# A change to a kernel

A Trainium2 kernel in Tile. Each change is traced through the code before it is run; then its result is given, and at the end why.

## The inputs

From the reference program:

~~~python
D_MODEL = 1024
BATCH = 1
SEQ = 512
DEPTH = 1
RET_HEADS = 8
RET_DK = 64
RET_DV = 128
DN_HEADS = 8
DN_DK = 128
DN_DV = 128
CHUNK = 128
SHORT_CONV = 4
FFN_CONV = 3
D_FF = 2816
ROPE_BASE = 10000.0
EPS = 1e-6
GN_EPS = 1e-5
RET_QK = RET_HEADS * RET_DK
RET_V = RET_HEADS * RET_DV
DN_QK = DN_HEADS * DN_DK
DN_V = DN_HEADS * DN_DV
SPLITS = (RET_QK, RET_QK, RET_V, RET_V, DN_QK, DN_QK, DN_V, DN_V, DN_HEADS, DN_HEADS, D_MODEL, D_MODEL)
D_IN = sum(SPLITS)
DN_CONV_CH = 2 * DN_QK + DN_V
kernel_name = "retention_gated_deltanet_convffn_hybrid"
_drawn_inputs = setup_inputs
def setup_inputs(seed: int = 0) -> dict:
    key = jax.random.key(seed)
    ks = jax.random.split(key, 20)
    f32 = jnp.float32
    nrm = lambda k, shape, s: jax.random.normal(k, shape, f32) * s
    dt = jnp.exp(jax.random.uniform(ks[6], (DEPTH, DN_HEADS), f32, np.log(1e-3), np.log(1e-1)))
    return {
        "x": jax.random.normal(ks[0], (BATCH, SEQ, D_MODEL), f32),
        "g_mix": 1.0 + nrm(ks[1], (DEPTH, D_MODEL), 0.05),
        "w_in": nrm(ks[2], (DEPTH, D_MODEL, D_IN), D_MODEL ** -0.5),
        "ret_norm_g": 1.0 + nrm(ks[3], (DEPTH, RET_V), 0.05),
        "dn_conv_w": nrm(ks[4], (DEPTH, SHORT_CONV, DN_CONV_CH), SHORT_CONV ** -0.5),
        "dn_a_log": jnp.log(jax.random.uniform(ks[5], (DEPTH, DN_HEADS), f32, 1.0, 16.0)),
        "dn_dt_bias": dt + jnp.log(-jnp.expm1(-dt)),
        "dn_norm_g": 1.0 + nrm(ks[7], (DEPTH, DN_DV), 0.05),
        "w_ret_br": nrm(ks[8], (DEPTH, RET_V, D_MODEL), RET_V ** -0.5),
        "w_dn_br": nrm(ks[9], (DEPTH, DN_V, D_MODEL), DN_V ** -0.5),
        "w_o": nrm(ks[10], (DEPTH, D_MODEL, D_MODEL), D_MODEL ** -0.5),
        "g_ffn": 1.0 + nrm(ks[11], (DEPTH, D_MODEL), 0.05),
        "w_up": nrm(ks[12], (DEPTH, D_MODEL, 2 * D_FF), D_MODEL ** -0.5),
        "ffn_conv_w": nrm(ks[13], (DEPTH, FFN_CONV, 2 * D_FF), FFN_CONV ** -0.5),
        "ffn_conv_b": nrm(ks[14], (DEPTH, 2 * D_FF), 0.01),
        "w_down": nrm(ks[15], (DEPTH, D_FF, D_MODEL), D_FF ** -0.5),
        "g_final": 1.0 + nrm(ks[16], (D_MODEL,), 0.05),
    }
def setup_inputs(seed=0):
    import zlib
    import numpy as np
    out = dict(_drawn_inputs(seed))
    spreads = {}
    factors = {'ret_norm_g': 3.634, 'dn_norm_g': 3.374, 'ffn_conv_b': 8.0}
    for name, (base, spread) in spreads.items():
        noise = np.random.default_rng([zlib.crc32(name.encode()), seed]).standard_normal(out[name].shape)
        drawn = base * np.exp(spread * noise) if base else spread * noise
        out[name] = __import__('jax').numpy.asarray(drawn.astype(out[name].dtype))
    for name, factor in factors.items():
        out[name] = (out[name] * factor).astype(out[name].dtype)
    return out
~~~

## The kernel

This version passes the check below. Parts that the changes do not touch are left out, as marked.

~~~python
import heapq
import math
from contextlib import ExitStack
import numpy as np
import concourse.bacc as bacc
import concourse.bass as bass
import concourse.tile as tile
from concourse import bass_utils, mybir
F32 = mybir.dt.float32
F32R = mybir.dt.float32r
AF = mybir.ActivationFunctionType
ALU = mybir.AluOpType
# ... lines 13 to 15 left out
P = 128
T = 512
D = 1024
NT = T // P
KT = D // P
H = 8
# ... lines 22 to 29 left out
P_GM, P_BA, P_CW, P_RG, P_DG, P_FW, P_FB, P_GF, P_N = 0, 8, 136, 232, 240, 241, 373, 417, 425
C_ID, C_U, C_QD, C_VD, C_GC, C_RC, C_RS, C_N = 0, 128, 256, 768, 776, 780, 1036, 1292
NK = NF // 2
HK = KT // 2
OUT, DOWN = 4, 5
INNER = (HK, HK, HK, HK, HK, NK)
OUT_ORDER = (0, 5, 2, 3, 4, 1, 6)
PRODUCTS = (("w11", "B11"), ("w12", "B21"), ("s2", "T2"), ("s1", "T1"), ("s3", "T3"), ("s4", "B22"), ("w22", "T4"))
WD = {"w11": 0, "w12": 1, "w21": 2, "w22": 3}
SUMS = (("s1", "w21", "w22"), ("s3", "w11", "w21"), ("s2", "w11", "s1"), ("s4", "w12", "s2"))
# ... lines 40 to 61 left out
class Order:
    HOP = 0.3
    def __init__(self):
# ... lines 65 to 70 left out
        self.done = None
    def issue(self, engine, us, banks=()):
        at = self.clock if self.now is None else self.now
        at = max(at, self.free.get(engine, 0.0))
        for b in banks:
            at = max([at, *(t + self.HOP for e, t in self.banks.get(b, {}).items() if e != engine)])
        self.done = self.free[engine] = at + us
        for b in banks:
            self.banks.setdefault(b, {})[engine] = self.done
    def product(self, us):
        self.clock += us
        self.done = self.clock
    def spawn(self, gen, after=0.0):
        self.n += 1
        heapq.heappush(self.tasks, ((self.clock if self.now is None else self.now) + after, self.n, gen))
    def poll(self):
        while self.tasks and self.tasks[0][0] <= self.clock:
            at, _, gen = heapq.heappop(self.tasks)
            self.now, self.done = at, None
            try:
                more = next(gen) or 0.0
                at = (at if self.done is None else self.done + self.HOP) + more
# ... lines 93 to 97 left out
    def hold(self, cond):
        while not cond():
            self.clock = max(self.clock, self.tasks[0][0])
            self.poll()
TABLES = (AF.Exp, AF.Silu, AF.Sigmoid)
# ... lines 103 to 129 left out
            if self.name == "vec" and any(a.tensor.name == self.last for a in aps):
# ... lines 131 to 163 left out
def body(nc, tc, ctx, io):
    sp = nc.sync
    order = Order()
    spawn, poll, hold = order.spawn, order.poll, order.hold
    vec = Engine(order, "vec", nc.vector, vec_cost)
# ... lines 169 to 171 left out
    const = ctx.enter_context(tc.tile_pool(name="const", bufs=1))
    heap = ctx.enter_context(tc.tile_pool(name="heap", bufs=1))
    wp = ctx.enter_context(tc.tile_pool(name="wp", bufs=1))
# ... lines 175 to 178 left out
    small = mix.enter_context(tc.tile_pool(name="small", bufs=1))
    late = []
    HEAP, HEAP2, RAWB, WB = 63, 16, 4, 4
    def S(name, dt=F32):
        return heap.tile([P, T], dt, name=name, tag="s", bufs=HEAP)
    def S2(name, dt=F32):
        return late[0].tile([P, T], dt, name=name, tag="s2", bufs=HEAP2)
    def s4(name, n=4, bufs=16):
        return mini.tile([P, n], F32, name=name, tag=f"n{n}", bufs=bufs)
    def PS(name):
        return psp.tile([P, T], F32, name=name, tag="ps")
    def v3(ap, n=4):
        return ap.rearrange("p (n f) -> p n f", n=n)
    def bc(ap, f=P):
        return ap.unsqueeze(2).to_broadcast([ap.shape[0], ap.shape[1], f])
    def ck(n, f=P):
        return slice(n * f, (n + 1) * f)
    PW = 0.6
    raws, ready = {}, {}
    count = dict(fetch=0, split=0, take=0, plain=0)
    free = [1]
    def fetch():
        while count["fetch"] < len(BLOCKS) and free[0]:
            free[0] -= 1
            i = count["fetch"]
            count["fetch"] += 1
            b = BLOCKS[i]
            n = 512 * b[4] if b[0] == "q" else D
            raw = wp.tile([P, n], F32, name="wraw", tag="wraw", bufs=RAWB)
            if b[0] == "q":
                sp.dma_start(raw, quarter(b[1], b[2])[:, 1024 * b[3]:1024 * b[3] + n])
            else:
                sp.dma_start(raw, io["w"][count["plain"]])
                count["plain"] += 1
            raws[i] = raw
    sums = {(s, n): dram.tile([P, 512 * INNER[s] + 64], F32, name=f"{n}_{s}") for s in range(DOWN + 1) for n, _, _ in SUMS}
    def quarter(s, name):
# ... lines 216 to 218 left out
        return (io["wd"] if s == DOWN else io["wm"][s])[WD[name]]
    made = set()
    def presum(ss, parts):
        todo, late = [], []
        for s in ss:
            steps = [(s, name, i, q) for add in (1, 2) for name, *src in SUMS for i in range(parts) for q in (src[add - 1],)]
# ... lines 225 to 227 left out
        for s, name, i, q, add in todo + late:
# ... lines 229 to 234 left out
    def pace():
        tick = const.tile([P, 1], F32, name="tick", tag="tick", bufs=2)
        tock = const.tile([P, 1], F32, name="tock", tag="tock", bufs=2)
        act.copy(tick, ones[:, :1])
        pool.tensor_scalar(tock, tick, 1.0, None, ALU.mult)
    def presums(todo, *times):
        for start, end, n in times:
            for i in range(n):
                while order.clock < start + (end - start) * i / n:
# ... lines 244 to 248 left out
    def weights():
        i = count["split"]
        if i == len(BLOCKS):
            return
        count["split"] += 1
        while i not in raws:
            yield 0.3
        raw = raws.pop(i)
        n = raw.shape[1]
        hi = wp.tile([P, n], F32R, name="whi", tag="whi", bufs=WB)
        act.copy(hi, raw)
        yield
        if BLOCKS[i][1] == "w_up":
            end = order.clock + 6.0
            while order.free.get("vec", 0.0) > order.now + 0.8 and order.now < end:
                yield 0.3
        lo = wp.tile([P, n], F32R, name="wlo", tag="wlo", bufs=WB)
        vec.tensor_tensor(lo, raw, hi.bitcast(F32), ALU.subtract)
        yield
        ready[i] = (hi, lo)
        free[0] += 1
        fetch()
    def take(kind):
        i = count["take"]
        count["take"] += 1
        assert BLOCKS[i][0] == kind
        hold(lambda: i in ready)
        hi, lo = ready.pop(i)
        n = 8 if kind == "c" else hi.shape[1] // 512
        return v3(hi, n), v3(lo, n)
    def used():
        spawn(weights(), 0.1)
    def mm3(ps, whi, wlo, xhi, xlo, start, stop):
# ... lines 282 to 292 stand in the diff
        return ps
    def dense_c_halves(x, names, ready_half, order_=(0, 1)):
        ws, pss = [], [PS(n) for n in names]
        for hf in order_:
            c = ck(hf, 256)
            for i, ps in enumerate(pss):
                if hf == order_[0]:
                    ws.append(take("c"))
                for k in range(KT):
                    hold(lambda: ready_half(hf, k))
                    mm3(ps[:, c], ws[i][0][:, k], ws[i][1][:, k], x[0][k][:, c], x[1][k][:, c], k == 0, k == KT - 1)
                    poll()
# ... lines 305 to 307 left out
    def dense_r(pss, x, k0=0, nb=4, last=KT, done=None, groups=(range(NT),), tail=1):
        blocks = {}
        parts = [ps if isinstance(ps, list) else [(slice(0, T), ps)] for ps in pss]
        def block(i, ts, part=None):
            if i not in blocks:
                blocks[i] = take("r")
            whi, wlo = blocks[i]
            hold(lambda: all(x(k0 + 2 * i + kk, t) for t in ts for kk in range(2)))
            for t in ts:
                for kk in range(2):
                    k = k0 + 2 * i + kk
                    for c, ps in parts[t] if part is None else (part,):
                        mm3(ps, *x(k, t), whi[:, kk, c], wlo[:, kk, c], k == 0, k == last - 1)
                        poll()
        for ts in groups:
            for i in range(nb - tail):
                block(i, ts)
                if ts is groups[-1]:
                    used()
            for t in ts:
                for n, part in enumerate(parts[t]):
                    for i in range(nb - tail, nb):
                        block(i, (t,), part)
                        if ts is groups[-1] and t == ts[-1] and n == len(parts[t]) - 1:
                            used()
                    spawn(done(t, *part))
    def product(p, opnd, nk, accs, tail=0):
# ... lines 335 to 337 left out
        def block(i, t, c, ps, first):
# ... lines 339 to 341 left out
            for kk in range(whi.shape[1]):
                k = 2 * i + kk
                hold(lambda: opnd(name, k, t))
# ... lines 345 to 350 left out
        for i in range(nb - tail):
            for t in range(2):
                for c, ps, first, _ in accs[t]:
                    block(i, t, c, ps, first)
            used()
        for t in range(2):
            for n, (c, ps, first, then) in enumerate(accs[t]):
# ... lines 358 to 361 left out
                spawn(then, 0.1 if tail else 0.1 + 0.7 * t)
    def by_half(x):
        def get(name, k, t):
            return (name, k) in x and tuple(a[:, ck(t)] for a in x[name, k])
# ... lines 366 to 368 left out
    def combine(raw, k, nk, y, z):
        b11, b12 = halves(raw[k])
        b21, b22 = halves(raw[k + nk])
        (t3, t1), (t2, t4) = halves(y), halves(z)
        vec.tensor_tensor(t3, b22, b12, ALU.subtract)
        vec.scalar_tensor_tensor(t2, t3, -1.0, b11, ALU.mult, ALU.subtract)
        vec.tensor_tensor(t1, b11, b12, ALU.subtract)
        vec.scalar_tensor_tensor(t4, t2, -1.0, b21, ALU.mult, ALU.subtract)
    full = slice(0, T)
    cst = const.tile([P, 256], F32, name="cst")
    cst2 = small.tile([P, C_N - 256], F32, name="cst2")
    prm = const.tile([P, P_N], F32, name="prm")
    ident = cst[:, C_ID:C_ID + P]
    umask = cst[:, C_U:C_U + P]
    ones = const.tile([P, P], F32, name="ones")
    vec.memset(ones, 1.0)
    mhalf = const.tile([P, 4], F32, name="mhalf")
    vec.memset(mhalf, -0.5)
    def rsqrt(out, ms):
        pool.tensor_tensor(out, ms, mhalf[:, :out.shape[1]], ALU.pow)
    def load_rows(src, n, S=S):
        g = [S(f"{n}{i}") for i in range(2)]
        for i in range(2):
            sp.dma_start(g[i], src[ck(i, T)].partition_broadcast(P))
        return g
    def row_scale(ssq, out):
        r = s4("rs", 1)
# ... lines 396 to 398 left out
    def split(dst_hi, dst_lo, src, scale=None):
        if scale is None:
            act.copy(dst_hi, src)
            yield
            vec.tensor_tensor(dst_lo, src, dst_hi.bitcast(F32), ALU.subtract)
        else:
            act.activation(dst_hi, src, AF.Identity, scale=scale)
            yield
            vec.scalar_tensor_tensor(dst_lo, src, scale, dst_hi.bitcast(F32), ALU.mult, ALU.subtract)
        yield
    def transpose4(src, name):
        pt = PS(name)
        for n in range(NT):
            pe.transpose(pt[:, ck(n)], src[:, ck(n)], ident)
        return pt
    xv = io["x"].rearrange("(t p) d -> t p d", p=P)
# ... lines 415 to 468 stand in the diff
        yield
        diag = S("diag")
        vec.tensor_tensor(v3(diag), ident.unsqueeze(1).to_broadcast([P, NT, P]), bc(rr), ALU.mult)
        yield
        pss = PS("pss")
        pe.matmul(pss, ones, diag, start=True, stop=True)
        yield
        R = S("R")
# ... lines 477 to 492 stand in the diff
        free[0] += RAWB - 3
        fetch()
# ... lines 495 to 501 stand in the diff
    def first_split(i, n):
        c = ck(n, T)
        yield from split(first_w[i][0][:, c], first_w[i][1][:, c], first_raw[i][:, c])
        first_ready.add((i, n))
# ... lines 506 to 517 stand in the diff
        return const.tile([P, H, NT], F32, name=name)
    def flat(a):
        return a.rearrange("p h n -> p (h n)")
    beta, G, nG, eG, egl, ekd = (hn(n) for n in ("beta", "G", "nG", "eG", "egl", "ekd"))
    g_dram = dram.tile([32, P], F32, name="g_dram")
    e_dram = dram.tile([32, P], F32, name="e_dram")
    have = set()
    def decays(pba):
        while not scale:
            yield 0.3
        ba_c = S("ba_c")
        vec.tensor_tensor(ba_c[:32], pba[:32], scale[0][:32], ALU.mult)
        two = const.tile([32, 16], F32, name="two")
        vec.tensor_tensor(two, ident[:32, :16], ident[:32, 16:32], ALU.add)
        yield
        pbt = PS("pbt")
        for t in range(NT):
            pe.matmul(pbt[:, ck(t, 16)], ba_c[:32, ck(t)], two, start=True, stop=True)
        ba = const.tile([P, NT, 16], F32, name="ba")
        e = const.tile([P, NT, 16], F32, name="e")
        ea = const.tile([P, H], F32, name="ea")
        yield
        vec.tensor_copy(ba, pbt[:, :64].rearrange("p (t c) -> p t c", c=16))
        vec.tensor_tensor(ba[:, :, 8:], ba[:, :, 8:], dtb.unsqueeze(1).to_broadcast([P, NT, H]), ALU.add)
        vec.scalar_tensor_tensor(e, ba, -1.0, ba, ALU.mult, ALU.min)
        yield
        act.activation(e, e, AF.Exp)
        act.activation(ea, alog, AF.Exp)
# ... lines 546 to 557 left out
        vec.scalar_tensor_tensor(pl, ba[:, :, 8:], 0.0, pl, ALU.max, ALU.add)
        gneg = hn("gneg")
        vec.scalar_tensor_tensor(gneg.rearrange("p h n -> p n h"), pl, -1.0,
                                 ea.unsqueeze(1).to_broadcast([P, NT, H]), ALU.mult, ALU.mult)
        num, den = t48("num"), t48("den")
        vec.scalar_tensor_tensor(num, ba[:, :, :8], 0.0, e[:, :, :8], ALU.is_ge, ALU.max)
# ... lines 564 to 567 left out
        pg = PS("pg")
        pe.matmul(pg[:, :32], umask, flat(gneg), start=True, stop=True)
        pe.matmul(pg[:, 32:64], ones, flat(gneg), start=True, stop=True)
# ... lines 571 to 575 left out
        vec.tensor_tensor(ekd, gl, G, ALU.subtract)
# ... lines 577 to 581 left out
        pgt = PS("pgt")
# ... lines 583 to 585 left out
        gt = const.tile([32, 2 * P], F32, name="gt")
        vec.tensor_copy(gt, pgt[:32, :2 * P])
        sp.dma_start(g_dram, gt[:, :P])
        sp.dma_start(e_dram, gt[:, P:])
        have.add("G")
    em, egb = {}, {}
    def row_of(d, h):
        return d[4 * h:4 * h + 4, :].rearrange("n f -> (n f)").partition_broadcast(P)
    def decay_tiles(hs):
        while "G" not in have:
            yield 0.3
        for h in hs:
            while h >= GH and "o" not in heads[h - GH]["got"]:
# ... lines 599 to 601 left out
    def decay_tile(h):
        gb = S(f"gb{h}")
        sp.dma_start(gb, row_of(g_dram, h))
# ... lines 605 to 607 left out
        act.activation(gb, gb, AF.Exp, scale=-1.0)
        yield
        em[h] = gb
    def conv_silu(ps, ci, name):
        w = prm[:, P_CW + 4 * ci:P_CW + 4 * ci + 4]
        acc = S(name)
        act.activation(acc, ps, AF.Identity, scale=w[:, 3:4])
        yield
        for j in (2, 1, 0):
            s = 3 - j
            vec.scalar_tensor_tensor(acc[:, s:], ps[:, :T - s], w[:, j:j + 1], acc[:, s:], ALU.mult, ALU.add)
        yield
        act.activation(acc, acc, AF.Silu)
# ... lines 621 to 638 left out
    heads = [dict(h=h, got=set()) for h in range(H)]
    keys = [0]
    def k_front(hd, ps):
        h = hd["h"]
        kT = hd["kT"] = yield from conv_silu(ps, 8 + h, f"k{h}")
        while h >= GH and "o" not in heads[h - GH]["got"]:
# ... lines 645 to 648 left out
        pkk = PS("pkk")
# ... lines 650 to 654 left out
        ssk = s4("ssk")
        for n in range(NT):
            act.activation(A[:, ck(n)], pkt[:, ck(n)], AF.Square, accum_out=ssk[:, n:n + 1])
        while "G" not in have:
            yield 0.3
        for n in range(NT):
            act.activation(ktok[:, ck(n)], pkt[:, ck(n)], AF.Identity, scale=ekd[:, h, n:n + 1])
        yield -0.9
        vec.tensor_scalar(ssk, ssk, EPS, None, ALU.add)
        rk = s4("rk")
# ... lines 665 to 667 left out
        while h not in em:
# ... lines 669 to 677 left out
        pool.affine_select(v3(em[h]), v3(em[h]), [[0, NT], [1, P]], ALU.is_ge, 0.0, base=0, channel_multiplier=-1)
        hd["c1"], hd["c2"] = c1, c2
        yield
        for b in range(4):
            sp.dma_start(a_dram[h // GH][b, h % GH].rearrange("n i j -> i n j"), v3(A)[R32[b], :, R32[b]])
        hd["got"].add("k")
    def row_decay(h):
        gb = S(f"egb{h}")
        sp.dma_start(gb, row_of(e_dram, h))
        return gb
    def q_front(hd, ps):
        h = hd["h"]
        gb = row_decay(h) if "G" in have else None
        qT = hd["qT"] = yield from conv_silu(ps, h, f"q{h}")
# ... lines 692 to 694 left out
        ssq = s4("ssqq")
# ... lines 696 to 700 left out
        rq = s4("rq")
# ... lines 702 to 706 left out
        while "k" not in hd["got"]:
# ... lines 708 to 710 left out
        pqk = PS("pqk")
# ... lines 712 to 719 left out
    def v_front(hd, ps):
        vT = yield from conv_silu(ps, 16 + hd["h"], f"v{hd['h']}")
        while "k" not in hd["got"]:
# ... lines 723 to 727 left out
        for n in range(NT):
            act.activation(hd["vtok"][:, ck(n)], pvt[:, ck(n)], AF.Identity, scale=hd["c1"][:, n:n + 1])
        hd["got"].add("v")
    def solve(g):
        group = heads[g * GH:(g + 1) * GH]
        while not all("k" in hd["got"] for hd in group):
            yield 0.3
        while g > 0 and not all("o" in hd["got"] for hd in heads[(g - 1) * GH:g * GH]):
# ... lines 736 to 738 left out
        for i in range(2):
            sp.dma_start(sa[i][:NP], adv[:, :, ck(i, 16)])
# ... lines 741 to 745 left out
        for j in range(31):
            shp = [NP, j + 1, 31 - j]
            a = sa[j // 16][:NP, j + 1:, j % 16].unsqueeze(1).to_broadcast(shp)
            tv, xv_ = v3(tmp[:NP, :(j + 1) * (31 - j)], j + 1), xx[:NP, :j + 1, j + 1:]
            vec.tensor_tensor(tv, a, xx[:NP, :j + 1, j:j + 1].to_broadcast(shp), ALU.mult)
            vec.tensor_tensor(xv_, xv_, tv, ALU.subtract)
            yield
        sp.dma_start(x_dram[g].rearrange("b h n i j -> (b h n) (i j)"), xx[:NP].rearrange("p a b -> p (a b)"))
        for b in range(4):
            sp.dma_start(tt_all[R32[b], :, R32[b]], x_dram[g][b].rearrange("h n j i -> j (h n) i"))
        yield 13.5
        spawn(solve_up(group))
    def solve_up(group):
        tt, ta, R = tt_all, ta_all, R32
        A = [v3(hd["A"])[:, n] for hd in group for n in range(NT)]
        for b, c in ((0, 0), (1, 1), (2, 0)):
            vec.transpose(ta[R[b], :, ck(c, 32)], tt[R[b], :, R[b]])
        pm = PS("pm0")
# ... lines 764 to 772 left out
        pm = PS("pm1")
# ... lines 774 to 778 left out
        act.copy(tt[R[0], :, R[1]], v3(pm[:32], NS))
        act.copy(tt[R[2], :, R[3]], v3(pm[R[1]], NS))
        vec.transpose(ta[R[1], :, :32], v3(pm[:32], NS))
# ... lines 782 to 784 left out
        pm = PS("pm2")
# ... lines 786 to 789 left out
        act.copy(ta[64:, half:], ta[:64, half:])
# ... lines 791 to 794 left out
        pms = [PS("pm3") for _ in range(2)]
# ... lines 796 to 799 left out
        for i, pm in enumerate(pms):
            act.copy(tt[:64, ck(i, half), 64:], v3(pm[:64], half))
# ... lines 802 to 806 left out
    def scan(pair, i):
        while not all({"q", "v"} <= hd["got"] for hd in pair):
# ... lines 809 to 811 left out
        ssqo = [s4("ssqo") for _ in E]
        st = [None for _ in E]
        for n in range(NT):
            c = ck(n)
            ps = v3(PS("psc"))
            qa, qb = [ps[:, 2 * e] for e in E], [ps[:, 2 * e + 1] for e in E]
            R = [hd["vtok"][:, c] for hd in pair]
            if n > 0:
# ... lines 820 to 822 left out
                R = [small.tile([P, P], F32, name="R", tag="R", bufs=4) for _ in E]
# ... lines 824 to 829 left out
            vn = [small.tile([P, P], F32, name="vn", tag="vn", bufs=4) for _ in E]
            for e in E:
                act.copy(vn[e], qb[e])
# ... lines 833 to 849 left out
            for e, hd in enumerate(pair):
                act.activation(o[e][:, c], qa[e], AF.Identity, scale=hd["rqs"][:, n:n + 1])
                spawn(scan_ssq(o[e][:, c], ssqo[e][:, n:n + 1]), 0.4)
            yield
        for e, hd in enumerate(pair):
            spawn(scan_end(hd, o[e], ssqo[e]), 0.8 + 0.8 * e)
    def scan_end(hd, o, ssqo):
        h = hd["h"]
        ms = s4("mso")
        vec.tensor_scalar(ms, ssqo, 1.0 / P, EPS, ALU.mult, ALU.add)
        r = s4("ro")
        yield
        rsqrt(r, ms)
        yield
        vec.tensor_tensor(v3(o), v3(o), bc(r), ALU.mult)
# ... lines 865 to 867 left out
        yield
        d = S(f"doT{h}")
        act.activation(d, pt, AF.Identity, scale=prm[:, P_DG:P_DG + 1])
        doT[h] = d
    def scan_ssq(o, ssq):
        junk = small.tile([P, P], F32, name="junk", tag="junk", bufs=1)
        act.activation(junk, o, AF.Square, accum_out=ssq)
        yield
    rc = cst2[:, C_RC - 256:C_RC].rearrange("p (t c) -> p t c", t=NT)
    rs = cst2[:, C_RS - 256:C_RS].rearrange("p (t c) -> p t c", t=NT)
    qdec = cst2[:, C_QD - 256:C_QD - 256 + T]
    vdec = cst2[:, C_VD - 256:C_VD - 248]
# ... lines 880 to 885 stand in the diff
        x, y = S(name), S("roty")
        v, yv = hv(ps), hv(y)
        vec.tensor_tensor(hv(x), v, rc[:, t].unsqueeze(1).to_broadcast([P, 8, 64]), ALU.mult)
        vec.tensor_tensor(yv[:, :, :32], v[:, :, 32:], rs[:, t, :32].unsqueeze(1).to_broadcast([P, 8, 32]), ALU.mult)
        vec.tensor_tensor(yv[:, :, 32:], v[:, :, :32], rs[:, t, 32:].unsqueeze(1).to_broadcast([P, 8, 32]), ALU.mult)
        vec.tensor_tensor(x, x, y, ALU.add)
        return x
    def rq_front(t, _, ps):
        x = rotary(ps, t, "qrot")
        yield PW
        pt = transpose4(x, "prqT")
        yield
        q = S(f"rqT{t}")
        vec.tensor_tensor(q, pt, qdec, ALU.mult)
        rqT[t] = v3(q)
    def rk_front(t, _, ps):
        x = rotary(ps, t, f"krot{t}")
        yield PW
        pt = transpose4(x, "prkT")
        yield
        k = S(f"rkT{t}")
        act.copy(k, pt)
        rkT[t], krot[t] = v3(k), v3(x)
# ... lines 909 to 915 stand in the diff
    roT = {}
    states = {}
    normed = []
    E64 = [ck(e, 64) for e in range(2)]
    def ret_scores(hp):
        pss = [PS("prs") for _ in range(2)]
        for n in range(NT):
            for r, ps in zip(E64, pss):
                pe.matmul(ps[:, ck(n)], rkT[n][r, hp], rqT[n][r, hp], start=True, stop=True)
        pk = PS("pkv")
        for n in range(NT - 1):
# ... lines 927 to 931 left out
        sTs = [S("sT") for _ in range(2)]
        for sT, ps in zip(sTs, pss):
            vec.tensor_tensor(v3(sT), v3(ps), umask.unsqueeze(1).to_broadcast([P, NT, P]), ALU.mult)
        return sTs, pk
    def ret_state(hp, pk):
        sts = states[hp]
        for n in range(NT - 1):
# ... lines 939 to 944 left out
            act.activation(st, st, AF.Identity, scale=gch[:, hp:hp + 1])
            sts.append(st)
            yield
    def ret_out(hp, sTs):
        pos = [PS("pro") for _ in range(2)]
# ... lines 950 to 964 left out
    def ret_norm(h, po):
# ... lines 966 to 971 left out
        rr, var = s4("rgn"), s4("rvar")
        vec.tensor_scalar(var, mv[:, :, 1], GN_EPS, None, ALU.add)
        yield
        rsqrt(rr, var)
        yield
        ro = S("ro")
        for n in range(NT):
            vec.tensor_scalar(ro[:, ck(n)], po[:, ck(n)], mv[:, n, 0:1], rr[:, n:n + 1], ALU.subtract, ALU.mult)
        yield PW
        normed.append(h)
# ... lines 982 to 984 left out
        act.activation(d, pt, AF.Identity, scale=prm[:, P_RG + h:P_RG + h + 1])
        roT[h] = d
    def ret_back():
        while any(a is None for a in (*rqT, *rkT, *(b for a in rv for b in a))):
            yield 0.3
        for hp in range(4):
            while "up" not in heads[GH - 1]["got"] or len(normed) < 2 * hp or keys[0]:
                yield 0.3
            yield 1.5
            sTs, pk = yield from ret_scores(hp)
            yield from ret_state(hp, pk)
            spawn(ret_out(hp, sTs))
            yield 8.0
    pba = PS("pba")
    def first_blocks():
        pss = [PS(n) for n in ("pk", "pq")]
        ws = [tuple(v3(a, KT) for a in w) for w in first_w]
        for k in range(KT):
            hold(lambda: k in g_ready)
            for i, ps in enumerate(pss):
                hold(lambda: (i, k // 4) in first_ready)
                mm3(ps, ws[i][0][:, k], ws[i][1][:, k], ghi[k], glo[k], k == 0, k == KT - 1)
                poll()
            for j, x in enumerate(gx):
# ... lines 1009 to 1015 stand in the diff
        while not scale:
            yield 0.3
        x = S("scaled")
        vec.tensor_tensor(x, ps, scale[0], ALU.mult)
        yield
        yield from front(hd, x)
    spawn(decay_tiles(range(GH)))
    def dn_front(g):
# ... lines 1024 to 1038 stand in the diff
    u_opnd, d_opnd, r_opnd = ({} for _ in range(3))
    sums_of = {}
    def combine_c(raw, x, c):
        y, z = S(f"{x}y{c}"), S(f"{x}z{c}")
        combine(raw, c, HK, y, z)
# ... lines 1044 to 1050 stand in the diff
        vec.tensor_tensor(sz, sz, src.pop(c), ALU.mult)
        raw[c] = sz
        yield
# ... lines 1054 to 1067 stand in the diff
        for (name, k), h, l in zip(names, halves(hi), halves(lo)):
            opnd[name, k] = h, l
    def part_of(opnd, name, k, src):
        hi, lo = halves(S("o", F32R))
        yield from split(hi, lo, src)
        opnd[name, k] = hi, lo
    now = [-1]
    def operands_c(opnd, raw, x, gap, since):
        if raw:
            for c in range(HK):
                while now[0] < since[0] or c not in raw:
                    yield 0.5
                spawn(part_of(opnd, "B11", c, raw[c][:, ck(0, 256)]))
                yield gap
            for c in range(HK):
                while now[0] < since[1] or c + HK not in raw:
                    yield 0.5
                spawn(parts_of(opnd, (("B21", c), ("B22", c)), raw[c + HK]))
                combine_c(raw, x, c)
                yield gap
        names = ("T3", "T1"), ("T2", "T4")
        for n, i in enumerate((1, 0)):
            for c in range(HK):
                while (x, c) not in sums_of or now[0] < since[2 + n]:
                    yield 0.5
                spawn(parts_of(opnd, [(name, c) for name in names[i]], sums_of[x, c][i]))
                yield gap
    def late_sums():
        while "up" not in heads[GH]["got"]:
            yield 0.5
        c = order.clock
        yield from presums(todo, (c, c + 68.0, 8), (c + 85.0, c + 85.0, 1))
    for src, raw, x in ((roT, rr_, "r"), (doT, dd, "d")):
        if x == "d":
# ... lines 1102 to 1108 stand in the diff
    spawn(all_operands())
    spawn(operands_c(r_opnd, rr_, "r", 2.0, (14, 15, 16, 17)))
    gates = [{}, {}]
    merged = {}
    o_raw, o_opnd = {}, {}
    def o_get(name, k, t):
        return (name, t) in o_opnd and tuple(a[:, ck(k)] for a in o_opnd[name, t])
    o_now = [-1]
    o_since = {"T3": 2, "B21": 3, "T4": 4}
    def o_split(name, t, src):
        while o_now[0] < o_since.get(name, -1):
            yield 0.5
        hi, lo = S(f"m{name}", F32R), S(f"m{name}", F32R)
        yield from split(hi, lo, src)
        o_opnd[name, t] = hi, lo
    def m_out(t, i, r):
# ... lines 1125 to 1129 left out
        act.copy(m, pt)
# ... lines 1131 to 1133 left out
        if name == "B12":
            t3 = S("mt3")
            vec.tensor_tensor(t3, o_raw["B22", half], m, ALU.subtract)
            t2 = o_raw["T2", half] = S("mt2")
            vec.scalar_tensor_tensor(t2, t3, -1.0, o_raw["B11", half], ALU.mult, ALU.subtract)
            spawn(o_split("T2", half, t2), 0.2)
            yield 0.5
            t1 = S("mt1")
            vec.tensor_tensor(t1, o_raw["B11", half], m, ALU.subtract)
            spawn(o_split("T1", half, t1), 0.2)
            spawn(o_split("T3", half, t3), 0.2)
        elif name == "B21":
            while o_now[0] < 3:
                yield 0.5
            t4 = S("mt4")
            vec.scalar_tensor_tensor(t4, o_raw["T2", half], -1.0, m, ALU.mult, ALU.subtract)
# ... lines 1150 to 1158 stand in the diff
        g = gates[s - 2].pop((t, i))
        if ps is None:
            vec.tensor_tensor(r, r, g, ALU.mult)
        else:
            vec.scalar_tensor_tensor(r, ps, -1.0, g, ALU.mult, ALU.mult)
        if s == 2:
            merged[t, i] = r
            return
        vec.tensor_tensor(r, r, merged.pop((t, i)), ALU.add)
        yield
        yield from m_out(t, i, r)
    def matrix(s, opnd):
        res = {}
        end = branch_end if s >= 2 else gate_end
        def copied(t, i, ps, sign=1.0):
            r = res[t, i] = (S2 if s % 2 else S)(f"res{s}")
            act.activation(r, ps, AF.Identity, scale=sign)
            yield
        def ended(t, i, ps, op):
# ... lines 1178 to 1180 left out
            yield from end(s, t, i, r, None)
        def only(t, i, ps):
            yield from end(s, t, i, (S2 if s % 2 else S)(f"res{s}"), ps)
        def prod(p, accs, tail=0):
            now[0] = len(PRODUCTS) * s + p
            product(p, by_half(opnd), HK, accs, tail)
        A, C = ([PS("py") for _ in range(2)] for _ in range(2))
# ... lines 1188 to 1190 left out
        E = [PS("py") for _ in range(2)]
        prod(3, [[(full, E[t], True, copied(2 + t, 1, E[t], -1.0))] for t in range(2)])
        prod(4, [[(full, A[t], False, ended(2 + t, 1, A[t], ALU.subtract))] for t in range(2)])
        prod(5, [[(full, E[t], False, ended(2 + t, 0, E[t], ALU.add))] for t in range(2)])
        prod(6, [[(full, A[t], False, only(t, 1, A[t]))] for t in range(2)], tail=1)
    matrix(0, u_opnd)
    hold(lambda: len(normed) == H and all("o" in hd["got"] for hd in heads))
    mix.close()
    late.append(ctx.enter_context(tc.tile_pool(name="heap2", bufs=1, reuse_waits="tile")))
    h1 = [[None] * 2 for _ in range(NT)]
    for s, opnd in ((1, u_opnd), (2, d_opnd), (3, r_opnd)):
        if s == 3:
            for t in range(NT):
                for i in range(2):
                    h1[t][i] = S(f"h1_{t}{i}")
                    sp.dma_start(h1[t][i], xv[t, :, ck(i, T)])
        matrix(s, opnd)
    u2hi = [S(f"u2hi{k}", F32R) for k in range(KT)]
    u2lo = [S(f"u2lo{k}", F32R) for k in range(KT)]
    ssqs = [s4("ssq1", 2) for _ in range(NT)]
    def o_into(t, i, ps, op, last=False):
# ... lines 1212 to 1216 left out
        act.activation(junk, h1[t][i], AF.Square, scale=1.0 / 32.0, accum_out=ssqs[t][:, i:i + 1])
# ... lines 1218 to 1220 left out
        rr = s4("rr", 1)
        yield from row_scale(ssqs[t], rr)
        yield
        for i2 in range(2):
            xs = S("hs")
            if i2:
                vec.tensor_scalar(xs, h1[t][i2], rr, None, ALU.mult)
            else:
                act.activation(xs, h1[t][i2], AF.Identity, scale=rr)
            spawn(u2_out(t, i2, xs), 0.6 * (i2 + 1))
    u2_ready = set()
# ... lines 1232 to 1237 left out
    def u2_split(t, k, ps):
        yield from split(u2hi[k][:, ck(t)], u2lo[k][:, ck(t)], ps, prm[:, P_GF + k:P_GF + k + 1])
        u2_ready.add((t, k))
    def fourth(t, ps):
        yield from o_into(2 + t, 1, ps, ALU.subtract)
        yield from o_into(2 + t, 0, ps, ALU.add, True)
    def bank():
        return [PS("po") for _ in range(2)]
    def o_product(p, accs, tail=0):
        o_now[0] += 1
        product(p, o_get, HK, accs, tail)
# ... lines 1249 to 1255 left out
    o_product(4, [[(full, A[t], False, o_into(2 + t, 1, A[t], ALU.subtract, True))] for t in range(2)], tail=2)
    C = bank()
    o_product(1, [[(full, C[t], True, o_into(t, 0, C[t], ALU.add, True))] for t in range(2)])
    o_product(6, [[(full, A[t], False, o_into(t, 1, A[t], ALU.subtract, True))] for t in range(2)], tail=2)
    u2 = (u2hi, u2lo)
    spawn(presums(presum((DOWN,), 4), (order.clock, order.clock + 200.0, 32)))
    def ffn_conv(ps, ci):
        w = prm[:, P_FW + 3 * ci:P_FW + 3 * ci + 3]
        acc = S2("acc")
        act.activation(acc, ps, AF.Identity, scale=w[:, 2:3], bias=prm[:, P_FB + ci:P_FB + ci + 1])
        yield
        for j in (1, 0):
            s = 2 - j
            vec.scalar_tensor_tensor(acc[:, s:], ps[:, :T - s], w[:, j:j + 1], acc[:, s:], ALU.mult, ALU.add)
# ... lines 1270 to 1273 left out
    def operand(name, k, src):
        x = S(f"{name}{k}", F32R)
        hi, lo = x[:, ck(0, 256)], x[:, ck(1, 256)]
        yield from split(hi, lo, src)
# ... lines 1278 to 1285 left out
    def ffn_a(j, ps):
        a = yield from ffn_conv(ps, j)
        act.activation(a, a, AF.Silu)
        gate[j] = a
        yield
    def ffn_b(j, ps):
        b = yield from ffn_conv(ps, NF + j)
        while j not in gate:
# ... lines 1294 to 1298 left out
        if j < NK:
            yield from operand("B11", j, r[:, ck(0, 256)])
# ... lines 1301 to 1309 left out
    spawn(ffn_b(1, dense_c(u2, "pb")))
    for j in range(2, NF):
        spawn(ffn_a(j, dense_c(u2, "pa")))
        spawn(ffn_b(j, dense_c(u2, "pb")))
    gfin = load_rows(io["g_final"], "gfin")
    ov = io["out"].rearrange("(t p) d -> t p d", p=P)
    ssqf = [s4("ssqf", 3) for _ in range(NT)]
# ... lines 1317 to 1319 left out
    def operands():
        for p, (_, name) in enumerate(PRODUCTS):
            if name == "B11":
                continue
            while at[0] < p - 1:
                yield 0.5
            for k in range(NK):
                while (name, k) not in act_raw:
# ... lines 1328 to 1331 left out
    def into(t, i, ps, op, c=slice(0, T), last=False):
# ... lines 1333 to 1341 left out
        act.activation(junk[:, c], hh[:, c], AF.Square, scale=1.0 / 32.0, accum_out=ssqf[t][:, n:n + 1])
        vec.tensor_tensor(g[:, c], hh[:, c], gfin[i][:, c], ALU.mult)
        yield
        sm = s4("sm", 1)
# ... lines 1346 to 1350 left out
        done[t] += c.stop - c.start
        if done[t] < D:
            return
        yield
        rr = s4("rr", 1)
        rsqrt(rr, sm)
        yield
        o = hg[t, 1 - i]
        act.activation(o, o, AF.Identity, scale=rr)
        vec.tensor_scalar(g, g, rr, None, ALU.mult)
        for k in (1 - i, i):
            sp.dma_start(ov[t, :, ck(k, T)], hg[t, k])
    done = [0] * NT
# ... lines 1364 to 1366 left out
    A, C, E = ([PS("pd") for _ in range(2)] for _ in range(3))
# ... lines 1368 to 1370 left out
    down(3, [[(full, E[t], True, into(2 + t, 1, E[t], ALU.subtract))] for t in range(2)])
    def fifth(t):
        yield from into(2 + t, 1, A[t], ALU.subtract, last=True)
        if t == 1:
            yield from into(1, 1, A[1], ALU.subtract)
    down(4, [[(full, A[t], False, fifth(t))] for t in range(2)])
    down(5, [[(full, E[t], False, into(2 + t, 0, E[t], ALU.add, last=True))] for t in range(2)])
    F = [PS("pd") for _ in range(2)]
    cs = [ck(n, 256) for n in range(2)]
    down(6, [[(full, A[0], False, into(0, 1, A[0], ALU.subtract, last=True))],
             [(c, f[:, :256], True, into(1, 1, f[:, :256], ALU.subtract, c, last=True)) for c, f in zip(cs, F)]],
         tail=4)
    hold(lambda: not order.tasks)
def constants():
# ... lines 1385 to 1389 left out
    gamma = 1.0 - 2.0 ** (-5.0 - np.arange(H, dtype=f8))
# ... lines 1391 to 1395 left out
    c[:, C_VD:C_VD + H] = gamma[None, :] ** -(idx[:, None] + 1.0)
    inv = (np.float32(10000.0) ** (-np.arange(0, RDK, 2, dtype=np.float32) / np.float32(RDK))).astype(np.float32)
    ang = (np.arange(T, dtype=np.float32)[:, None] * inv[None, :]).astype(f8)
# ... lines 1399 to 1403 left out
def pack_weights(ws):
    w = np.empty((len(PLAIN), P, D), np.float32)
    for i, b in enumerate(PLAIN):
        if b[0] == "c":
            m = ws[b[1]][:, b[2]:b[2] + P].reshape(KT, P, P)
# ... lines 1409 to 1416 left out
def pack_params(g_mix, g_ffn, dn_conv_w, ret_norm_g, dn_norm_g, ffn_conv_w, ffn_conv_b, w_in):
    p = np.empty((P, P_N), np.float32)
    p[:, P_GM:P_GM + 8] = g_mix.reshape(KT, P).T
    p[:, P_GF:P_GF + 8] = g_ffn.reshape(KT, P).T
    p[:, P_CW:P_CW + 96] = dn_conv_w.T.reshape(24, P, 4).transpose(1, 0, 2).reshape(P, 96)
    p[:, P_RG:P_RG + 8] = ret_norm_g.reshape(8, P).T
    p[:, P_DG] = dn_norm_g
    p[:, P_FW:P_FW + 132] = ffn_conv_w.T.reshape(44, P, 3).transpose(1, 0, 2).reshape(P, 132)
    p[:, P_FB:P_FB + 44] = ffn_conv_b.reshape(44, P).T
    p[:, P_BA:P_BA + P] = w_in[:, DB:DB + 16].reshape(KT, P, 16).transpose(1, 0, 2).reshape(P, P)
    return p
def kernel(**inputs):
# ... lines 1429 to 1445 left out
    io = {k: nc.dram_tensor(k, v.shape, F32, kind="ExternalInput").ap() for k, v in arrays.items()}
    io["out"] = nc.dram_tensor("out", (T, D), F32, kind="ExternalOutput").ap()
# ... lines 1448 to 1454 left out
~~~

## The check

Each version is built for the chip and then run in the instruction-level simulator with its race detector on. The run must end, and the outputs must be finite and agree with the reference within bounds. A version can fail by a data race, a semaphore race, a deadlock, NaN or inf, wrong values, a read of memory that it has not written, or a refusal by the build. The simulator fills memory that was never written with NaN and refuses most reads of bytes that still belong to an earlier tile. Tile gives a tile its slot at its first write; tiles of one tag take their slots in the order in which the code first writes them, while other ready work may be reordered; a deadlock over slots is found when the kernel is built. The race detector takes semaphore waits and drains, with what follows from them, as order. Queue order serves between TensorE's matmuls and transposes, except in the row-tile case below; on another engine it does not order a compute instruction's write after an earlier compute instruction's read, whatever the distance. It also counts as data races, when nothing orders them, two engines on one PSUM bank and 32-partition quadrant, reads included; two matmuls from different row tiles of one tiling mode into one bank and quadrant; and two Pool instructions in which different Q7 cores both read or both write the same 16 partitions, the cores being counted from each operand's start partition. A wait on an engine's compute instruction covers its earlier compute instructions. Most reads of SBUF or PSUM bytes last written under another tensor's name are refused, padding included.

## Change 1, to the kernel above

~~~diff
--- before.py
+++ after.py
@@ -282,11 +282,10 @@
         pe.matmul(ps, whi, xhi, start=start, stop=False)
         pe.matmul(ps, whi, xlo, start=False, stop=False)
         pe.matmul(ps, wlo, xhi, start=False, stop=stop)
-    def dense_c(x, name, ready=range(KT)):
+    def dense_c(x, name):
         whi, wlo = take("c")
         ps = PS(name)
         for k in range(KT):
-            hold(lambda: k in ready)
             mm3(ps, whi[:, k], wlo[:, k], x[0][k], x[1][k], k == 0, k == KT - 1)
             poll()
         used()
@@ -415,54 +414,66 @@
     xt = [S(f"xt{k}") for k in range(KT)]
     alog = const.tile([P, H], F32, name="alog")
     dtb = const.tile([P, H], F32, name="dtb")
-    sp.dma_start(prm[:, :P_CW], io["prm"][:, :P_CW])
     first_raw = [wp.tile([P, D], F32, name="wraw", tag="wraw", bufs=RAWB) for _ in range(2)]
     count["fetch"] = count["plain"] = 2
-    for k in range(KT):
-        sp.dma_start(xt[k], io["xt"][k])
-        if k in (0, 1, 3, 4):
-            i, c = (k % 3) % 2, ck(k // 3, T)
-            sp.dma_start(first_raw[i][:, c], io["w"][i, :, c])
-    sp.dma_start(cst[:, :P], io["cst"][:, :P])
-    sp.dma_start(prm[:, P_CW:], io["prm"][:, P_CW:])
-    fetch()
-    sp.dma_start(cst[:, P:], io["cst"][:, P:256])
-    sp.dma_start(alog, io["dn_a_log"].partition_broadcast(P))
-    sp.dma_start(dtb, io["dn_dt_bias"].partition_broadcast(P))
-    sp.dma_start(cst2, io["cst"][:, 256:])
+    def load_x(*ks):
+        for k in ks:
+            sp.dma_start(xt[k], io["xt"][k])
+    def load_w(i, n):
+        sp.dma_start(first_raw[i][:, ck(n, T)], io["w"][i, :, ck(n, T)])
+    def load_rest():
+        sp.dma_start(cst[:, :P], io["cst"][:, :P])
+        sp.dma_start(prm[:, P_CW:], io["prm"][:, P_CW:])
+        fetch()
+        sp.dma_start(cst[:, P:], io["cst"][:, P:256])
+        sp.dma_start(alog, io["dn_a_log"].partition_broadcast(P))
+        sp.dma_start(dtb, io["dn_dt_bias"].partition_broadcast(P))
+        sp.dma_start(cst2, io["cst"][:, 256:])
+    sp.dma_start(prm[:, :P_BA], io["prm"][:, :P_BA])
+    load_x(0)
+    load_w(0, 0)
+    load_w(1, 0)
+    load_x(1)
+    sp.dma_start(prm[:, P_BA:P_CW], io["prm"][:, P_BA:P_CW])
+    then = {0: (2, lambda: (load_x(2, 3), load_w(0, 1))), 1: (4, lambda: (load_x(4), load_w(1, 1), load_x(5))),
+            2: (6, lambda: (load_x(6, 7), load_rest()))}
     warm = PS("warm")
-    for _ in range(13):
+    for _ in range(10):
         pe.matmul(warm[:, :P], ones, ones, start=True, stop=True)
     order.clock = 0.0
     ghi = [S(f"ghi{k}", F32R) for k in range(KT)]
     glo = [S(f"glo{k}", F32R) for k in range(KT)]
     gx = (ghi, glo)
-    uhi = [S(f"uhi{k}", F32R) for k in range(KT)]
-    ulo = [S(f"ulo{k}", F32R) for k in range(KT)]
-    u = (uhi, ulo)
-    g_ready, u_ready = set(), set()
-    scale = []
-    squares = []
+    g_ready, squares = set(), []
+    scale, row_scale_, minus = [], [], []
     def g_split(k):
         act.activation(ghi[k], xt[k], AF.Identity, scale=prm[:, P_GM + k:P_GM + k + 1])
+        if k in then:
+            tile_, load = then[k]
+            act.copy(xt[tile_][:, :1], ones[:, :1])
+            load()
+        yield
+        vec.scalar_tensor_tensor(glo[k], xt[k], prm[:, P_GM + k:P_GM + k + 1], ghi[k].bitcast(F32), ALU.mult, ALU.subtract)
+        yield
+        g_ready.add(k)
+        spawn(square(k), 0.6)
+    def square(k):
         sq = S("sq")
         act.activation(sq, xt[k], AF.Square, scale=1.0 / 32.0)
-        yield -0.5
-        vec.scalar_tensor_tensor(glo[k], xt[k], prm[:, P_GM + k:P_GM + k + 1], ghi[k].bitcast(F32), ALU.mult, ALU.subtract)
-        yield
-        g_ready.add(k)
+        yield
         squares.append(sq)
-        if k:
+        if len(squares) > 1:
             vec.tensor_tensor(squares[0], squares[0], sq, ALU.add)
             yield
-        if k == KT - 1:
+        if len(squares) == KT:
             yield from row_scales(squares[0])
     def row_scales(total):
         pss = PS("pss")
         for t in range(NT):
             pe.matmul(pss[:, t:t + 1], total[:, ck(t)], ones[:, :1], start=True, stop=True)
         yield
-        ms, rr = s4("msx"), s4("rrx")
+        ms = s4("msx")
+        rr, nrr = (const.tile([P, NT], F32, name=n) for n in ("rrx", "nrrx"))
         vec.tensor_scalar(ms, pss[:, :NT], EPS, None, ALU.add)
         yield
         rsqrt(rr, ms)
@@ -477,16 +488,11 @@
         act.copy(R, pss)
         yield
         scale.append(R)
-        for k in range(KT):
-            spawn(u_make(k))
-            yield 0.7
-    def u_make(k):
-        vec.scalar_tensor_tensor(xt[k], xt[k], prm[:, P_GM + k:P_GM + k + 1], scale[0], ALU.mult, ALU.mult)
-        yield
-        yield from split(uhi[k], ulo[k], xt[k])
-        u_ready.add(k)
+        vec.tensor_scalar(nrr, rr, -1.0, None, ALU.mult)
+        row_scale_.append(rr)
+        minus.append(nrr)
     for k in range(KT):
-        spawn(g_split(k), (3.9, 5.4, 6.8, 7.5, 9.0, 10.4, 11.1, 11.8)[k])
+        spawn(g_split(k), (3.7, 6.1, 6.9, 7.7, 9.0, 10.4, 11.1, 11.8)[k])
     def fetch_more():
         while "G" not in have:
             yield 0.5
@@ -495,7 +501,7 @@
         yield
     spawn(fetch_more(), 12.0)
     ba_w = const.tile([P, KT, 32], F32R, name="ba_w")
-    spawn(split(ba_w[:, :, :16], ba_w[:, :, 16:], v3(prm[:, P_BA:P_BA + P], KT)), 3.5)
+    spawn(split(ba_w[:, :, :16], ba_w[:, :, 16:], v3(prm[:, P_BA:P_BA + P], KT)), 6.3)
     first_w = [tuple(wp.tile([P, D], F32R, name=f"w{n}", tag=f"w{n}", bufs=WB) for n in ("hi", "lo")) for _ in range(2)]
     first_ready = set()
     count["split"] = count["take"] = 2
@@ -506,12 +512,12 @@
         if n:
             free[0] += 1
             fetch()
-    for (i, n), at_ in {(0, 0): 4.6, (1, 0): 6.1, (0, 1): 8.2, (1, 1): 9.7}.items():
+    for (i, n), at_ in {(0, 0): 4.5, (1, 0): 5.3, (0, 1): 9.0, (1, 1): 10.0}.items():
         spawn(first_split(i, n), at_)
     for i in range(2, WB):
         spawn(weights(), (16.0, 18.0)[i - 2])
-    def u_tile(k, t):
-        return uhi[k][:, ck(t)], ulo[k][:, ck(t)]
+    def g_tile(k, t):
+        return ghi[k][:, ck(t)], glo[k][:, ck(t)]
     def t48(name):
         return const.tile([P, NT, H], F32, name=name)
     def hn(name):
@@ -880,6 +886,15 @@
     gch = cst2[:, C_GC - 256:C_GC - 252]
     rqT, rkT, krot = [None] * NT, [None] * NT, [None] * NT
     rv = [[None, None] for _ in range(NT)]
+    def ret_tables():
+        while not minus:
+            yield 0.3
+        yield 8.0
+        for tab in (rc, rs):
+            vec.tensor_tensor(tab, tab, bc(row_scale_[0], 64), ALU.mult)
+        vec.tensor_tensor(vdr, vdec.unsqueeze(1).to_broadcast([P, NT, H]), bc(row_scale_[0], H), ALU.mult)
+    vdr = const.tile([P, NT, H], F32, name="vdr")
+    spawn(ret_tables(), 20.0)
     def rotary(ps, t, name):
         def hv(a):
             return a.rearrange("p (h c) -> p h c", c=64)
@@ -909,7 +924,7 @@
     def rv_front(c):
         def done(t, _, ps):
             v = S(f"rv{t}{c}")
-            vec.tensor_tensor(v3(v), v3(ps), bc(vdec[:, 4 * c:4 * c + 4]), ALU.mult)
+            vec.tensor_tensor(v3(v), v3(ps), bc(vdr[:, t, 4 * c:4 * c + 4]), ALU.mult)
             rv[t][c] = v
             yield
         return done
@@ -1009,7 +1024,7 @@
                 pe.matmul(pba[:32], ba_w[:, k], x[k], start=(k + j == 0), stop=(k + j == KT))
             poll()
         for i in range(2):
-            spawn(weights(), 2.5 + 2.5 * i)
+            spawn(weights(), 0.1 + 8.0 * i)
         spawn(decays(pba), 0.2)
         return pss
     def scaled(front, hd, ps):
@@ -1024,15 +1039,13 @@
         for hd in heads[g * GH:(g + 1) * GH]:
             done = first_blocks() if hd["h"] == 0 else []
             for i, (f, n) in enumerate(((k_front, "pk"), (q_front, "pq"), (v_front, "pv"))):
-                raw = hd["h"] < 2
-                ps = done[i] if i < len(done) else dense_c(gx, n) if raw else dense_c(u, n, u_ready)
-                spawn(scaled(f, hd, ps) if raw else f(hd, ps))
+                spawn(scaled(f, hd, done[i] if i < len(done) else dense_c(gx, n)))
         spawn(solve(g))
     dn_front(0)
     for front in (rq_front, rk_front, rv_front(0), rv_front(1)):
         if front is rk_front:
             spawn(decay_tiles(range(GH, H)), 75.0)
-        dense_r([PS("pr") for _ in range(NT)], u_tile, done=front)
+        dense_r([PS("pr") for _ in range(NT)], g_tile, done=front)
     spawn(ret_back())
     dn_front(1)
     dd, rr_, uu = ({} for _ in range(3))
@@ -1044,7 +1057,9 @@
         sums_of[x, c] = y, z
     def gate_out(ps, c, src, raw, x):
         sz = S(f"{x}{c}")
-        act.activation(sz, ps, AF.Silu)
+        vec.tensor_tensor(sz, ps, scale[0], ALU.mult)
+        yield
+        act.activation(sz, sz, AF.Silu)
         while c not in src:
             yield 0.3
         yield
@@ -1054,14 +1069,14 @@
     def u_raw():
         for k in (0, 4, 1, 5, 2, 6, 3, 7):
             uu[k] = S(f"ur{k}")
-            vec.tensor_tensor(uu[k], uhi[k].bitcast(F32), ulo[k].bitcast(F32), ALU.add)
+            vec.tensor_tensor(uu[k], ghi[k].bitcast(F32), glo[k].bitcast(F32), ALU.add)
             yield 3.0
             if k >= HK:
                 combine_c(uu, "u", k - HK)
                 yield 1.0
     for k in range(HK):
         for i, (j, t) in (("B11", (0, 0)), ("B21", (1, 0)), ("B22", (1, 1))):
-            u_opnd[i, k] = tuple(a[k + HK * j][:, ck(t, 256)] for a in u)
+            u_opnd[i, k] = tuple(a[k + HK * j][:, ck(t, 256)] for a in gx)
     def parts_of(opnd, names, src):
         hi, lo = S("oh", F32R), S("ol", F32R)
         yield from split(hi, lo, src)
@@ -1102,7 +1117,7 @@
             spawn(u_raw(), 8.0)
             spawn(late_sums())
         for c in range(8):
-            spawn(gate_out(dense_c(u, "pz"), c, src, raw, x))
+            spawn(gate_out(dense_c(gx, "pz"), c, src, raw, x))
     def all_operands():
         yield from operands_c(u_opnd, None, "u", 1.2, (0, 0, 0, 0))
         yield from operands_c(d_opnd, dd, "d", 2.0, (8, 9, 12, 13))
@@ -1150,9 +1165,9 @@
             spawn(o_split("T4", half, t4), 0.2)
     def gate_end(s, t, i, r, ps):
         if ps is None:
-            act.activation(r, r, AF.Sigmoid)
+            act.activation(r, r, AF.Sigmoid, scale=row_scale_[0][:, t:t + 1])
         else:
-            act.activation(r, ps, AF.Sigmoid, scale=-1.0)
+            act.activation(r, ps, AF.Sigmoid, scale=minus[0][:, t:t + 1])
         gates[s][t, i] = r
         yield
     def branch_end(s, t, i, r, ps):
~~~

### Trace

1. Hunks in order.
- `dense_c`: the `ready` argument and its `hold` go.
- Loads: `prm` is split at `P_BA`; `xt[2..7]`, the second weight halves and `load_rest` move into `then`; warm-up goes from 13 to 10 matmuls; `uhi`/`ulo` go.
- `g_split`: new `act.copy(xt[tile_][:, :1], ones[:, :1])` before each deferred load; squares move to `square`.
- `row_scales`: `rr`, `nrr` become `const` tiles of [128, 4].
- `u_make` goes; spawn times of `g_split`, the `ba_w` split, `first_split` and `weights` change; `g_tile` replaces `u_tile`.
- New `ret_tables`: scales `rc`, `rs` in place and writes `vdr` [128, 4, 8]; `rv_front` reads `vdr`.
- `dn_front`: all 24 projections pass through `scaled`; `gate_out` multiplies by `scale[0]`; `u_raw` and `u_opnd` use `ghi`/`glo`; `gate_end` takes a per-row sigmoid scale.

2. Trace order at the start. Tile draws dependencies from the order in which instructions are traced, so each read must be traced after its load. Tasks pop by time.
- 3.7: `g_split(0)` reads `xt[0]`, then traces loads of `xt[2]`, `xt[3]`, `w(0,1)`.
- 4.5 and 5.3: `first_split(0,0)` and `(1,0)` read halves loaded at the top.
- 6.1: `g_split(1)` traces `xt[4]`, `w(1,1)`, `xt[5]`.
- 6.3: the `ba_w` split reads `prm[:, 8:136]`, loaded at the top.
- 6.9: `g_split(2)` reads `xt[2]` (from 3.7), then traces `xt[6]`, `xt[7]`, `load_rest`.
- 7.7 to 11.8: k = 3..7; `xt[3]` from 3.7, `xt[4]`, `xt[5]` from 6.1, `xt[7]` from 6.9. `first_split(0,1)` at 9.0 and `(1,1)` at 10.0 follow their loads.
Every read has its load ahead of it in the trace.

3. The pacing copy. ScalarE writes fp32 ones into column 0 of `xt[2]`, then `load_x(2, 3)` writes the whole tile. This is a write after write on one tile, which Tile tracks, so the DMA waits on the copy and overwrites the column. The copy comes before `load()` in the code, and `g_split(2)` reads later still. The same holds for `xt[4]` and `xt[6]`; no stray 1.0 survives. Its ScalarE neighbours write other tiles, `ghi[k]` and `first_w` among them.

4. Late constants. `load_rest` is traced at 6.9. `ident` is first read in `row_scales` (after the eighth square, past 11.8) and in `decays`, spawned after `first_blocks`. `prm[:, P_CW:]` is read by `conv_silu`, behind `while not scale`. `cst2` is read by `ret_tables` no earlier than 20.0. `fetch()` in `load_rest` takes the third of four `wraw` slots with `free = [1]`; `weights` at 16.0 loops on `while i not in raws`. All close.

5. Squares. `square(k)` appends `sq` and traces its add in the same resumption, so the appends count 1..8 and the adds number seven. `len(squares) == KT` is tested after a `yield`: could the seventh task see 8 and run `row_scales` twice? `g_split(6)` and `g_split(7)` start at 11.1 and 11.8, a gap of 0.7. The resumption after the add comes one VectorE add plus `HOP` 0.3 later, and the eighth append is delayed by ScalarE work of `g_split(7)` and its own Square. The cost functions are left out. A second run would see the eighth add already traced and produce the same values in fresh tiles, with index `[0]` used throughout, so the numbers are unaffected; only the repeated `const` names with one slot would be at risk.

6. Removed `hold` in `dense_c`. It is now called with `gx` or `u2`. `first_blocks` holds on `k in g_ready` for k = 0..7 before any `dense_c(gx, ...)`. For `u2` the default `range(KT)` was always true. Nothing is lost.

7. Algebra. Before, u = x·g·r with r per token; now products use x·g and r is applied afterwards.
- Column form (`scaled`, `gate_out`): `ps` has tokens on the free axis, and `scale[0]` is r broadcast over partitions; one PSUM input, one SBUF input, legal on VectorE.
- Row form (`dense_r`): tokens of tile t lie on partitions, `rr[:, t]` matches. Rotary is linear: x = v·(rc·r) + swap(v)·(rs·r). `rc` is 256 columns as [128, 4, 64], `bc(rr, 64)` is [128, 4, 64]. `vdr[p, t, h] = vdec[p, h]·rr[p, t]`, sliced `4c:4c+4` to [128, 4] and broadcast to [128, 4, 128].
- Gates: operands are split `by_half` on tokens; do the sums mix tokens with different r? `combine` forms T1..T4 across token halves, but each finished block (t, i) is the exact product for token tile t, so `rr[:, t]` after the sum is right. `ended(2 + t, ...)` passes tiles 2 and 3; `only(t, 1, A[t])` holds the negated result, previously `scale=-1.0`, now `nrr[:, t]`. With x normal, r is near 1, so rounding hardly changes.

8. `ret_tables` against its readers. No flag guards `rotary` or `rv_front`. If `rq_front` were traced first it would use unscaled tables; `rv_front` would read unwritten `vdr`. `ret_tables` first runs at 20.0. `row_scales` starts near 13 to 14 and has about six hops, so `minus` fills around 20; with `yield 8.0` the tables are traced near 28 to 30. The readers follow `dn_front(0)`: with two groups of 8 heads, GH = 4, so 12 projections of 24 matmuls with 512 columns. The first two end after 11.8, ten more follow at roughly 5 each on the warm-clock figure of about 216 ns per matmul in the Trainium skill, page "TensorE: Matmul & The Clock Gate", then three `dense_r` blocks. That gives at least 60; the modelled cost per matmul is left out, yet `yield 8.0` and the other constants share this scale. All three writes are traced in one resumption, well ahead.

9. In-place ScalarE. `gate_out` writes `sz` on VectorE, then Silu in place, then the multiply by `src`; each is a tracked dependency on one tile. `row_scale_[0]` in `gate_end` is filled long before `matrix(0, ...)`, and `rr` sits in `const`, outside `mix.close()`.

10. Slots. Tag "s" has 63. Sixteen `uhi`/`ulo` tiles go; `ghi`/`glo` now live until `matrix(1)`, exactly the life `u` had, and `xt` ends after the squares. `R` is now held until the last `gate_out`, and added is one short `scaled` tile per front, formerly for heads 0 and 1 only. During group 1 that adds two to four live tiles, against an early peak 16 lower. The full count cannot be formed. PSUM banks are now released after one multiply rather than after the convolution. `const` grows by `rrx`, `nrrx`, `vdr`: 16 + 16 + 128 bytes plus padding per partition.

11. Weighing. No fault is certain. The riskiest new access is the unguarded read of `vdr` and the scaled `rc`/`rs`, closed by `spawn(ret_tables(), 20.0)` with `yield 8.0` running inside `dn_front(0)`. A slot deadlock on tag "s" or a doubled `row_scales` remains possible. The version is expected to pass.

Verdict before the run: it passes the check (chance of passing: 72 in 100).

### Result

The version read memory that it had not written, or went out of bounds.

~~~text
RuntimeError: Attempt to read data for sbuf tensor ba_w_153 (id: 39) accessed memory that's partially uninitialized
~~~

## Trying a fix

The message names `ba_w` and calls the memory it read partially uninitialized; 153 and 39 are the tool's labels. `ba_w` is written by one `split`: ScalarE fills columns `:16`, and after a `yield` VectorE fills `16:`. Its reader is the `pba` matmul in `first_blocks`, which takes all 32 columns. That loop holds on `g_ready` and `first_ready`, never on `ba_w`. The change moved the split from 3.5 to 6.3, while `g_split(0)` starts at 3.7 and the first weight halves at 4.5 and 5.3. So block `k = 0` likely reached its matmul before the low half was traced, and no dependency was drawn. A repair must trace both halves before the first read. A flag with a `hold` does so at any start time; an earlier spawn would rest on timing again.

~~~diff
--- before.py
+++ after.py
@@ -502,5 +502,9 @@
     spawn(fetch_more(), 12.0)
     ba_w = const.tile([P, KT, 32], F32R, name="ba_w")
-    spawn(split(ba_w[:, :, :16], ba_w[:, :, 16:], v3(prm[:, P_BA:P_BA + P], KT)), 6.3)
+    ba_ready = []
+    def ba_split():
+        yield from split(ba_w[:, :, :16], ba_w[:, :, 16:], v3(prm[:, P_BA:P_BA + P], KT))
+        ba_ready.append(True)
+    spawn(ba_split(), 6.3)
     first_w = [tuple(wp.tile([P, D], F32R, name=f"w{n}", tag=f"w{n}", bufs=WB) for n in ("hi", "lo")) for _ in range(2)]
     first_ready = set()
@@ -1021,4 +1025,5 @@
                 mm3(ps, ws[i][0][:, k], ws[i][1][:, k], ghi[k], glo[k], k == 0, k == KT - 1)
                 poll()
+            hold(lambda: ba_ready)
             for j, x in enumerate(gx):
                 pe.matmul(pba[:32], ba_w[:, k], x[k], start=(k + j == 0), stop=(k + j == KT))
~~~

`ba_ready` fills only after both writes of `ba_w` are traced, so each `pba` matmul gets its dependencies. The hold adds no tile and can always end, since `ba_split` waits on nothing. It moves the modelled clock a little, which may shift later tracing and slot order on tag "s". The failing version had already been built, so a slot deadlock is unlikely. A later fault that this early read hid, in the scaled tables or the gates, remains the main risk. Chance of passing: 85 in 100.

The patched version passed the check.

The pass confirms that flagging both halves of `ba_w` and holding before `pba` cures the fault; the patched version was not run on a chip. The order of the two writes at the failing read was inferred over left-out cost functions. The hold gives up tracing the first `pba` matmul, and what follows it in the loop, ahead of the split. `rc`, `rs` and `vdr` still have no flag: `ret_tables` precedes their readers by timing, another place to mend.

## Why change 1 failed

The deciding rule comes from the code: `poll` traces a task only when the modelled clock reaches it. Tile draws dependencies from trace order, so a write traced after the read cannot supply that read. In the passing kernel only timing protected the read: 3.5 lay ahead of 3.9, 4.6 and 6.1.

A chip would be harmed too (not run): stale SBUF bytes would enter `pba`, and `decays` sums both halves through `two` into `ba`.

The trace in hindsight. Step 2 fell short at a line that is true in itself: "6.3: the `ba_w` split reads `prm[:, 8:136]`, loaded at the top." It checked the split's input and left out the reader of its output. Its close, "Every read has its load ahead of it in the trace", covered DMA loads only. Step 6 visited `first_blocks` for `g_ready` alone.

Step 8 asked the right question of `vdr`, whether the writer is traced before a reader that has no flag; the same question put to `ba_w` would have shown the gap. Step 11 is false where it calls the read of `vdr`, `rc` and `rs` "the riskiest new access": the read of `ba_w` had no flag either, and far less time before it.

Step 8 is also loose in two places: its "two groups of 8 heads" can only mean two groups of 4, as its own `GH = 4` and 12 projections show, and `rq_front` reads `rc` from the first `dense_r` block on, not after three. The doubled `row_scales` of step 5 and the slot deadlock of step 10 concern lines that the patched version keeps unchanged; neither showed as a failure when that version was built and run.

To carry over. When a change delays a task, or lets its reader come sooner, in a kernel that traces by a modelled clock, find the first reader of every tile that the task writes. Check that a `hold`, a wait loop or the order of the code itself puts that read after the write in the trace. A reader with none of these is protected by timing alone, and the new times must be checked.
